# A change to a kernel

A Trainium2 kernel in Tile. Each change is traced through the code before it is run; then its result is given, and at the end why.

## The inputs

From the reference program:

~~~python
D_MODEL = 2048
BATCH = 1
SEQ = 512
DEPTH = 1
MIX_WIDTH = D_MODEL
CONV_CH = MIX_WIDTH // 2
CONV_GROUPS = 8
CONV_K = 31
GDN_HEAD_DIM = 128
GDN_V_HEADS = (MIX_WIDTH // 2) // GDN_HEAD_DIM
GDN_QK_HEADS = GDN_V_HEADS // 2
GDN_K_WIDTH = GDN_QK_HEADS * GDN_HEAD_DIM
GDN_V_WIDTH = GDN_V_HEADS * GDN_HEAD_DIM
SHORT_CONV_K = 4
CHUNK = 64
D_FF = ((8 * D_MODEL // 3 + 255) // 256) * 256
FFN_CONV_K = 3
EPS = 1e-6
IN_WIDTH = 2 * CONV_CH + 2 * GDN_K_WIDTH + 2 * GDN_V_WIDTH + 2 * GDN_V_HEADS
kernel_name = "hymba_style_conformer_conv_gated_deltanet_convffn"
_drawn_inputs = setup_inputs
def setup_inputs(seed: int = 0) -> dict:
    key = jax.random.key(seed)
    ks = jax.random.split(key, 24)
    L = DEPTH
    def nrm(k, shape, scale):
        return jax.random.normal(k, shape, jnp.float32) * scale
    dt = jnp.exp(jax.random.uniform(ks[10], (L, GDN_V_HEADS), jnp.float32,
                                    np.log(1e-3).astype(np.float32), np.log(1e-1).astype(np.float32)))
    return {
        "x": nrm(ks[0], (BATCH, SEQ, D_MODEL), 1.0),
        "mix_norm_g": 1.0 + nrm(ks[1], (L, D_MODEL), 0.02),
        "w_in": nrm(ks[2], (L, D_MODEL, IN_WIDTH), D_MODEL ** -0.5),
        "conv_dw_w": nrm(ks[3], (L, CONV_K, CONV_CH), CONV_K ** -0.5),
        "conv_dw_b": nrm(ks[4], (L, CONV_CH), 0.02),
        "conv_ln_g": 1.0 + nrm(ks[5], (L, CONV_CH), 0.02),
        "conv_ln_b": nrm(ks[6], (L, CONV_CH), 0.02),
        "conv_pw_w": nrm(ks[7], (L, CONV_CH, CONV_CH), CONV_CH ** -0.5),
        "conv_pw_b": nrm(ks[8], (L, CONV_CH), 0.02),
        "gdn_conv_w": nrm(ks[9], (L, SHORT_CONV_K, 2 * GDN_K_WIDTH + GDN_V_WIDTH), SHORT_CONV_K ** -0.5),
        "gdn_a_log": jnp.log(jax.random.uniform(ks[11], (L, GDN_V_HEADS), jnp.float32, 1.0, 16.0)),
        "gdn_dt_bias": dt + jnp.log(-jnp.expm1(-dt)),
        "gdn_norm_g": 1.0 + nrm(ks[12], (L, GDN_HEAD_DIM), 0.02),
        "w_out": nrm(ks[13], (L, MIX_WIDTH, D_MODEL), MIX_WIDTH ** -0.5),
        "ffn_norm_g": 1.0 + nrm(ks[14], (L, D_MODEL), 0.02),
        "w_up": nrm(ks[15], (L, D_MODEL, 2 * D_FF), D_MODEL ** -0.5),
        "ffn_conv_w": nrm(ks[16], (L, FFN_CONV_K, D_FF), FFN_CONV_K ** -0.5),
        "ffn_conv_b": nrm(ks[17], (L, D_FF), 0.02),
        "w_down": nrm(ks[18], (L, D_FF, D_MODEL), D_FF ** -0.5),
        "final_norm_g": 1.0 + nrm(ks[19], (D_MODEL,), 0.02),
    }
def setup_inputs(seed=0):
    import zlib
    import numpy as np
    out = dict(_drawn_inputs(seed))
    spreads = {}
    factors = {'mix_norm_g': 3.407,
     'conv_dw_b': 19.443,
     'conv_ln_g': 44.416,
     'conv_ln_b': 52.816,
     'conv_pw_b': 35.264,
     'gdn_norm_g': 7.378,
     'ffn_norm_g': 11.71,
     'ffn_conv_b': 16.857,
     'final_norm_g': 8.491}
    for name, (base, spread) in spreads.items():
        noise = np.random.default_rng([zlib.crc32(name.encode()), seed]).standard_normal(out[name].shape)
        drawn = base * np.exp(spread * noise) if base else spread * noise
        out[name] = __import__('jax').numpy.asarray(drawn.astype(out[name].dtype))
    for name, factor in factors.items():
        out[name] = (out[name] * factor).astype(out[name].dtype)
    return out
~~~

## The kernel

This version passes the check below. Parts that the changes do not touch are left out, as marked.

~~~python
import heapq
from collections import Counter, deque
from contextlib import ExitStack
from itertools import chain
import numpy as np
import concourse.bacc as _bacc
import concourse.bass as bass
import concourse.tile as tile
from concourse import mybir
from concourse._compat import with_exitstack
from concourse.bass_utils import run_bass_kernel_spmd
F32 = mybir.dt.float32
BF16 = mybir.dt.bfloat16
F32R = mybir.dt.float32r
AF = mybir.ActivationFunctionType
ALU = mybir.AluOpType
AX = mybir.AxisListType
P = 128
T = 512
NB = 4
D = 2048
KT = D // P
CH = 1024
NC = CH // P
NH = 8
NG = 4
DFF = 5632
NF = DFF // P
CHUNKS = 2
FC = NF // CHUNKS
FP = -(-FC // 4)
EPS = 1e-6
TAPS = 31
ORDER = [
# ... lines 35 to 38 left out
KH = KT // 2
PAIRS = [m for j in range(KH) for m in (j, j + KH)]
D_PRE, D_LEFT, D_RIGHT = 8, 38, 24
SPLIT_TILES = 1
BA_LAG = 3
WARM = 12
ENGINES = {getattr(mybir.EngineType, n) for n in ("PE", "DVE", "Activation", "Pool", "SP")}
COLS = [
    ("mix_g", KT), ("ffn_g", KT), ("fin_g", KT),
    ("dw_w", NC * TAPS), ("dw_b", NC), ("ln_g", NC), ("ln_b", NC), ("pw_b", NC),
    ("qkv_w", 16 * 4), ("norm_g", 1), ("fc_w", NF * 3), ("fc_b", NF),
    ("a_log", NH), ("dt_bias", NH),
]
OFF = {}
NP_ = 0
# ... lines 54 to 56 left out
CONSTS = [("ident", P), ("upper", P), ("strict", P), ("ones", P), ("m32", 64), ("sel", 16)]
COFF = {}
NCST = 0
for _n, _c in CONSTS:
    COFF[_n] = NCST
    NCST += _c
class Event:
    def __init__(self):
        self.done = False
        self.waiters = []
class Engine:
    def __init__(self, flow, name, eng):
        self.flow = flow
        self.name = name
        self.eng = eng
    def __getattr__(self, op):
        f = getattr(self.eng, op)
        def call(*args, **kw):
            names = ("out", "in_") if op in ("copy", "dma_start", "tensor_copy") else ("out",)
            kw.update(zip(names, args))
            args = args[len(names) :]
            out = kw["out"]
            ins = [v for k, v in kw.items() if k != "out" and hasattr(v, "tensor")]
            ins += [v for v in args if hasattr(v, "tensor")]
            self.flow.account(self.name, op, out, ins, kw)
            if op in ("memset", "iota"):
                return f(out, *args)
            return f(**kw) if not args else f(out, *args, **{k: v for k, v in kw.items() if k != "out"})
        return call
class Flow:
    SEM = 0.14
    LEAD = 0.5
    MARGIN = 0.5
    EARLY = 0.0
# ... lines 91 to 96 left out
        self.live = Counter()
# ... lines 98 to 106 left out
    def now(self):
        return self.clock["pe"]
    def tile(self, pool, shape, dt, tag, bufs, name):
        t = pool.tile(list(shape), dt, tag=tag, bufs=bufs, name=name)
        ring = self.rings.setdefault((id(pool), tag), [])
        key = self.key(t)
        if len(ring) == bufs:
            old = min((n for n in ring if n in self.freed), key=lambda n: self.last.get(n, 0.0), default=ring[0])
            ring.remove(old)
            self.avail[key] = self.last.get(old, 0.0)
        ring.append(key)
        return t
    def key(self, ap):
        n = ap.tensor.name
        return n if not n.startswith(("scr_d", "scr_n", "scr_o", "scr_y", "scr_a", "scr_x", "x2")) else (n, ap.offset)
    def account(self, eng, op, out, ins, kw):
# ... lines 123 to 172 left out
        for k in ki + [ko]:
            self.last[k] = max(self.last.get(k, 0.0), end)
    def spawn(self, gen, delay=0.0, event=None):
        ev = event or Event()
        self._push(self.now + delay, gen, ev)
        return ev
    def _push(self, t, gen, ev):
        heapq.heappush(self.heap, (t, self.seq, gen, ev))
        self.seq += 1
    def finish(self, ev):
        ev.done = True
        for w in ev.waiters:
            w[0] -= 1
            if w[0] == 0:
                self._push(self.now, w[1], w[2])
    def when(self, aps, early):
        t = 0.0
        for ap in aps:
            r, e = self.ready.get(self.key(ap), (0.0, None))
            t = max(t, r + self.SEM + 0.05 * (e == "pe"))
        return t - self.EARLY if early else t + self.MARGIN
# ... lines 194 to 227 left out
    def job(self, gen, front=False):
        (self.jobs.appendleft if front else self.jobs.append)([gen, 0.0])
    def tick(self):
        self.run()
        self.pump()
    def idle(self, cond):
        while not cond():
            t = self.now + 0.2
            if not self.jobs and self.heap:
                t = max(t, self.heap[0][0])
            elif not self.jobs:
                raise RuntimeError("nothing left to wait for")
            self.stall += t - self.now
            self.log.append((round(self.now, 1), round(t - self.now, 2), "idle"))
            self.clock["pe"] = t
            self.tick()
    def drain(self, events):
        self.idle(lambda: all(e.done for e in events))
    def settle(self, n):
        self.idle(lambda: len(self.jobs) <= n)
    def matmul(self, out, lhsT, rhs, start=True, stop=True):
        self.tensor.matmul(out=out, lhsT=lhsT, rhs=rhs, start=start, stop=stop)
    def transpose(self, out, in_, identity):
        self.tensor.transpose(out=out, in_=in_, identity=identity)
def N(*aps):
    return aps, False
def S(*aps):
    return aps, True
PSUM_NAMES = {
# ... lines 257 to 260 left out
def tile_trunk(ctx: ExitStack, tc: tile.TileContext, xT, w_k, w_ba, w_m, pw, w_out, w_up, w_down, par_d, cst_d, out):
    nc = tc.nc
    fl = Flow(nc)
    V, ACT, POOL, SP = fl.vector, fl.scalar, fl.gpsimd, fl.sync
    ctx.enter_context(tc.manual_schedule(engines=ENGINES))
    cpool = ctx.enter_context(tc.tile_pool(name="const", bufs=1))
    wpool = ctx.enter_context(tc.tile_pool(name="wts", bufs=1))
    actx, a2ctx, cctx, gctx = [ExitStack() for _ in range(4)]
    apools = [
        c.enter_context(tc.tile_pool(name=n, bufs=1, side="right", reuse_waits="tile"))
        for c, n in ((actx, "acts1"), (a2ctx, "acts2"))]
    bpool = cctx.enter_context(tc.tile_pool(name="conf", bufs=1, side="right"))
    gpool = gctx.enter_context(tc.tile_pool(name="gdn", bufs=1))
    acc_ps = ctx.enter_context(tc.tile_pool(name="acc_ps", bufs=1, space=bass.MemoryType.PSUM))
    misc_ps = ctx.enter_context(tc.tile_pool(name="misc_ps", bufs=1, space=bass.MemoryType.PSUM))
    dram = ctx.enter_context(tc.tile_pool(name="scratch", bufs=1, space=bass.MemoryType.DRAM))
    uid = [0]
    def nm(s):
        uid[0] += 1
        return f"{s}_{uid[0]}"
    def A(name, second=False):
        return fl.tile(apools[second], [P, T], F32R, "a", KT, nm(name))
    G_BUFS = {"kk": 8, "cv": 4, "qs": 2, "vb": 4, "qkd": 3, "qkm": 1, "o": 2, "oT": 1, "nL": 2, "s3": 3}
    C_BUFS = {"u": 5, "ca": 2, "cf": 3, "y": 1}
    def B(tag, name, dt=F32, shape=(P, T)):
        if tag in C_BUFS:
            return fl.tile(bpool, shape, dt, tag, C_BUFS[tag], nm(name))
        return fl.tile(gpool, shape, dt, tag, G_BUFS[tag], nm(name))
    def DE(name, shape):
        return fl.tile(gpool, shape, F32, "DE", 4, nm(name))
    def acc(name="acc"):
        fl.idle(lambda: fl.live["acc"] < 4)
        fl.live["acc"] += 1
        t = fl.tile(acc_ps, [P, T], F32, "acc", 4, nm(name))
        owner[t.tensor.name] = "acc"
        return t
    def misc(name="misc"):
        return fl.tile(misc_ps, [P, T], F32, "misc", 4, nm(name))
    def sm(name, cols, bufs=2, rows=P, pool=None):
        return fl.tile(pool or gpool, [rows, cols], F32, name, bufs, nm(name))
    owner = {}
    def alloc(tag, name, shape):
        fl.live[tag] += 1
        if tag == "misc":
            t = misc(name)
        elif tag == "acc":
            t = fl.tile(acc_ps, [P, T], F32, "acc", 4, nm(name))
        elif tag == "DE":
            t = DE(name, shape)
        elif tag == "s3":
            t = B(tag, name, shape=(P, 256))
        else:
            t = B(tag, name)
        owner[t.tensor.name] = tag
        return t
    def room(tag):
        return {"misc": 4, "acc": 4, "DE": 4, **G_BUFS, **C_BUFS}[tag] - fl.live[tag]
    queues = {}
    def turn(tag, n):
        q = queues.setdefault(tag, deque())
        me = object()
        q.append(me)
        while q[0] is not me or room(tag) < n:
            yield 0.2
        q.popleft()
    def G(tag, name, shape=None):
        yield from turn(tag, 1)
        return alloc(tag, name, shape)
    def G2(tag, *names):
        yield from turn(tag, len(names))
        return [alloc(tag, n, None) for n in names]
    def free(*tiles):
        for t in tiles:
            fl.live[owner.pop(t.tensor.name)] -= 1
            fl.freed.add(t.tensor.name)
    par = cpool.tile([P, NP_ - KT], F32, name="par")
    mix_g = cpool.tile([P, KT], F32, name="mix_g")
    cst = cpool.tile([P, NCST], F32, name="cst")
    ACT.dma_start(mix_g, par_d[:, 0:KT])
    def pc(n, i=0, w=1):
        return par[:, OFF[n] - KT + i : OFF[n] - KT + i + w]
    def cc(n, w):
        return cst[:, COFF[n] : COFF[n] + w]
# ... lines 344 to 349 left out
    mhalf = cpool.tile([P, 32], F32, name="mhalf")
    V.memset(mhalf, -0.5)
    warm = sm("warm", 4, 1, pool=cpool)
    ACT.copy(out=warm, in_=mhalf[:, 0:4])
    wz = cpool.tile([P, T], BF16, name="wz")
    V.memset(wz, 0.0)
    wps = misc("warm")
    for _ in range(WARM):
        fl.matmul(wps, lhsT=wz[:, 0:P], rhs=wz)
    def b4(ap):
        return ap.unsqueeze(1).to_broadcast([P, NB, P])
    def b4s(ap):
        return ap.unsqueeze(2).to_broadcast([P, NB, P])
    def v4(ap):
        return ap.rearrange("p (b c) -> p b c", b=NB)
    def blk(b):
        return slice(b * P, (b + 1) * P)
    def rsqrt_pow(src, cols, name, pool=None):
        r = sm(name, max(cols, NB), bufs=4, pool=pool)[:, 0:cols]
        POOL.tensor_tensor(out=r, in0=src, in1=mhalf[:, 0:cols], op=ALU.pow)
        return r
    plan, raws, pieces = [], [], deque()
    nsplit = [0, 0]
    up_done = []
    def load_next():
        i = len(raws)
        if i < (len(plan) if up_done else up_at + 3):
            src, n, step = plan[i]
            raw = fl.tile(wpool, [P, 1024], F32, "raw", 3, nm("wraw"))
            for o in range(0, n, n if i else step):
                e = o + (n if i else step)
                SP.dma_start(raw[:, o:e], src[:, o:e])
            raws.append(raw)
    def split_piece():
        i, o = nsplit
        if i >= len(plan):
            return
        if i == up_at + 2:
            have = len(pieces)
            for _ in up:
                if len(pieces) > have:
                    return
                yield
            nsplit[:] = [i + 1, 0]
            i, o = nsplit
        n, step = plan[i][1:]
        w = min(step, n - o)
        src = raws[i][:, o : o + w]
        if i >= len(plan) - 3 * SPLIT_TILES:
            hi, lo = DT("whi"), DT("wlo")
        else:
            hi = fl.tile(wpool, [P, 512], F32R, "hi", 4, nm("whi"))
            lo = fl.tile(wpool, [P, 512], F32R, "lo", 4, nm("wlo"))
        ACT.copy(out=hi[:, :w], in_=src)
        yield
        V.tensor_tensor(out=lo[:, :w], in0=src, in1=hi[:, :w].bitcast(F32), op=ALU.subtract)
        pieces.append((hi, lo))
        if o + w < n:
            nsplit[1] = o + w
        else:
            nsplit[:] = [i + 1, 0]
            load_next()
    def mm3(ps, whi, wlo, xhi, xlo, first, last):
        fl.matmul(ps, lhsT=whi, rhs=xhi, start=first, stop=False)
        fl.matmul(ps, lhsT=whi, rhs=xlo, start=False, stop=False)
        fl.matmul(ps, lhsT=wlo, rhs=xhi, start=False, stop=last)
        fl.tick()
    def mtile(xs, release=None):
        ps = acc()
        n = len(xs)
        k = 0
        while k < n:
            hi, lo = pieces.popleft()
            step = split_piece()
            for j in range(min(4, n - k, 8 - k % 8)):
                if xs[k] is None:
                    fl.idle(lambda: xs[k] is not None)
                sl = blk(j)
                mm3(ps, hi[:, sl], lo[:, sl], xs[k][0], xs[k][1], k == 0, k == n - 1)
                next(step, None)
                k += 1
                if release:
                    release(k - 1)
            for _ in step:
                pass
        return ps
    def half_tiles(xs, tiles, kept, half):
        ts = slice(half * 256, (half + 1) * 256)
        n = len(xs)
        for m in range(tiles):
            ps = acc()
            for k in range(n):
                if k % 4 == 0:
                    step = iter(())
                    if half == 0:
                        kept.append(pieces.popleft())
                        step = split_piece()
                hi, lo = kept[m * FP + k // 4]
                sl = blk(k % 4)
                mm3(ps[:, 0:256], hi[:, sl], lo[:, sl], xs[k][0][:, ts], xs[k][1][:, ts], k == 0, k == n - 1)
                next(step, None)
                if k % 4 == 3 or k == n - 1:
                    for _ in step:
                        pass
            yield ps
    def plan_tile(src, n):
        for o in range(0, n, 1024):
            plan.append((src[:, o : min(o + 1024, n)], min(1024, n - o), 512))
    def plan_all():
        for k in range(0, KT, 2):
            plan.append((w_k[:, k * 384 : (k + 2) * 384], 768, 384))
        for i in range(w_m.shape[0]):
            plan_tile(w_m[i], D)
        for m in PAIRS:
            plan_tile(w_out[m][:, 0:1024], 1024)
        for m in range(NC):
            plan_tile(pw[m], 1024)
        for m in PAIRS:
            plan_tile(w_out[m][:, 1024:2048], 1024)
        for i, j in ((0, 0), (1, 1), (1, 0)):
            plan_tile(w_up[i][:, j * 1024 : (j + 1) * 1024], 1024)
        for c in range(CHUNKS):
            for m in range(KT):
                plan_tile(w_down[c, m], FC * P)
    def split_scaled(src, g, name, alloc):
        hi = alloc(name + "h")
        lo = alloc(name + "l")
        ACT.activation(out=hi, in_=src, func=AF.Copy, scale=g)
        V.scalar_tensor_tensor(out=lo, in0=src, scalar=g, in1=hi.bitcast(F32), op0=ALU.mult, op1=ALU.subtract)
        return hi, lo
    def split_plain(src, name):
        hi = A(name + "h", True)
        lo = A(name + "l", True)
        ACT.copy(out=hi, in_=src)
        V.tensor_tensor(out=lo, in0=src, in1=hi.bitcast(F32), op=ALU.subtract)
        return hi, lo
    def add_square(src, total, alloc):
        if total is None:
            total = alloc("sqsum")
            ACT.activation(out=total, in_=src, func=AF.Square)
        else:
            sq = alloc("sq")
            ACT.activation(out=sq, in_=src, func=AF.Square)
            V.tensor_tensor(out=total, in0=total, in1=sq, op=ALU.add)
        return total
    def rms_rows(parts, blocks):
        yield N(*parts)
        ps = yield from G("misc", "stat")
        for b in blocks:
            for i, t in enumerate(parts):
                fl.matmul(
                    ps[:, b : b + 1], lhsT=t[:, blk(b)], rhs=ones[:, 0:1], start=i == 0, stop=i == len(parts) - 1)
        n, b0 = len(blocks), blocks[0]
        ms = sm("ms", NB, pool=cpool)
        V.tensor_scalar(out=ms[:, 0:n], in0=ps[:, b0 : b0 + n], scalar1=1.0 / D, scalar2=EPS, op0=ALU.mult, op1=ALU.add)
        free(ps)
        r = rsqrt_pow(ms[:, 0:n], n, "rstd", cpool)
# ... lines 507 to 511 left out
    def rms_stats(total, bcast):
        r, ps2 = yield from rms_rows([total], range(NB))
        ACT.copy(out=bcast, in_=ps2)
        free(ps2)
        return r
    def rstd_tile(name):
        return fl.tile(cpool, [P, T], F32, "rstdb", 1, name)
    rstd_bc = rstd_tile("rstd1_bc")
    scr_n = dram.tile([NH * NB, P, P], F32, name="scr_n")
    scr_d = dram.tile([NH, P, T], F32, name="scr_d")
    scr_y = dram.tile([NC, P, T], F32, name="scr_y")
    scr_o = dram.tile([NH, P, T], F32, name="scr_o")
    scr_x = dram.tile([KT, P, T], F32, name="scr_x")
    scr_a = dram.tile([NF, P, T], F32, name="scr_a")
    scr_s, scr_t, scr_e = [dram.tile([NH * NB, P, 32], F32, name=n) for n in ("scr_s", "scr_t", "scr_e")]
    def nrows(h):
        return scr_n[h * NB : (h + 1) * NB].rearrange("b i j -> i b j")
# ... lines 529 to 533 left out
    bah = [DE("bah", (P, 8, P)) for _ in range(2)]
    xtmp = lambda name: B("kk" if name == "x" else "vb", name)
    plan_all()
    up_at = len(plan) - 3 - CHUNKS * KT * 3
    xts = []
    def load_x():
        xs = B("kk", "x")
        SP.dma_start(xs, xT[len(xts)])
        xts.append(xs)
    def split_ba():
        POOL.memset(baw[:, KT * 16 :], 0.0)
        zpad = baw[:, KT * 16 : KT * 16 + 96].unsqueeze(1).to_broadcast([P, 8, 96])
        for i in range(2):
            src = baw[:, i * 128 : (i + 1) * 128].rearrange("p (k c) -> p k c", k=8)
            ACT.copy(out=bah[i][:, :, 0:16].bitcast(F32R), in_=src)
            V.tensor_tensor(out=bah[i][:, :, 16:32].bitcast(F32R), in0=src, in1=bah[i][:, :, 0:16], op=ALU.subtract)
            V.tensor_copy(bah[i][:, :, 32:P].bitcast(F32R), zpad)
    def ba_product(k):
        bw = bah[k // 8][:, k % 8, :].bitcast(F32R)
        fl.matmul(ba_ps, lhsT=bw, rhs=xg[k][0], start=k == 0, stop=False)
        fl.matmul(ba_ps, lhsT=bw, rhs=xg[k][1], start=False, stop=k == KT - 1)
    load_x()
    load_next()
    for _ in range(2):
# ... lines 558 to 564 left out
        for _ in range(1 if k else 2):
# ... lines 566 to 568 left out
        hi, lo = split_scaled(xs, mix_g[:, k : k + 1], "xg", lambda n: A(n, k >= KH))
# ... lines 570 to 588 left out
    for _ in range(2):
        for _ in split_piece():
            pass
    gt = {n: gpool.tile([P, w], F32, name=n) for n, w in (
        ("beta", 32), ("nbeta", 32), ("graw", 32), ("ea", NH), ("eg", 96), ("nbeg", 32), ("baT", 64))}
    beta, nbeta, graw, ea, eg, nbeg = [gt[n] for n in ("beta", "nbeta", "graw", "ea", "eg", "nbeg")]
    graw_h, graw_l = [gpool.tile([P, 32], F32R, name=n) for n in ("graw_h", "graw_l")]
    upper_r = gpool.tile([P, P], F32R, name="upper_r")
    ACT.copy(out=upper_r, in_=upper)
# ... lines 598 to 601 left out
        ACT.copy(out=ba_sb[0:32, :], in_=ba_ps[0:32, :])
# ... lines 603 to 618 left out
        V.scalar_tensor_tensor(out=sp[1], in0=ay, scalar=-1.0, in1=ay, op0=ALU.mult, op1=ALU.min)
# ... lines 620 to 645 left out
        for _ in horner():
            yield 0.2
        ACT.copy(out=graw_h, in_=graw)
        V.tensor_tensor(out=graw_l, in0=graw, in1=graw_h.bitcast(F32), op=ALU.subtract)
# ... lines 650 to 659 left out
        V.tensor_tensor(out=nbeg, in0=nbeta, in1=eg[:, 0:32], op=ALU.mult)
    def conv_silu(ps, ti, name, tag=None):
        yield S(ps)
        raw, a = yield from G2("cv", name + "r", name + "a")
        V.tensor_tensor(out=raw, in0=ps, in1=rstd_bc, op=ALU.mult)
# ... lines 665 to 681 left out
    def inv_norm(sq, mul, name):
        yield S(sq)
        a = sm("l2a", NB)
        V.tensor_reduce(out=a, in_=v4(sq), op=ALU.add, axis=AX.X)
        V.tensor_scalar(out=a, in0=a, scalar1=EPS, scalar2=mul, op0=ALU.add, op1=ALU.mult)
        return rsqrt_pow(a, NB, name)
    def transpose4(src):
        yield N(src)
        ps = yield from G("misc", "tr")
        for b in range(NB):
            fl.transpose(out=ps[:, blk(b)], in_=src[:, blk(b)], identity=ident)
        return ps
# ... lines 694 to 709 left out
        V.tensor_tensor(out=v4(kt), in0=v4(tp), in1=b4s(rk), op=ALU.mult)
# ... lines 711 to 713 left out
        ACT.copy(out=kTg, in_=tp2)
# ... lines 715 to 728 left out
        V.tensor_tensor(out=v4(kkm), in0=v4(kk), in1=b4(strict), op=ALU.mult)
# ... lines 730 to 757 left out
        fl.spawn(dec_out(g, decs), event=dec_ev[g])
# ... lines 759 to 763 left out
    def dec_out(g, decs):
        for i in range(2):
            tp3 = yield from transpose4(decs[i])
            yield S(tp3)
            ACT.copy(out=decs[i], in_=tp3)
            SP.dma_start(scr_d[2 * g + i], decs[i])
            free(tp3, decs[i])
    def inversion(chains):
        POOL.memset(ti_, 0.0)
        POOL.memset(ti_.rearrange("p i j -> p (i j)")[:, 0 : 1024 : 33], 1.0)
        yield chains
        yield S(ls)
        fl.job(inversion_steps(), True)
    def inversion_steps():
        tmp = yield from G("qkm", "invt")
        for j in range(31):
            n, w = 31 - j, j + 1
            tv = tmp[:, 0 : n * w].rearrange("p (a b) -> p a b", b=w)
            V.tensor_tensor(
                out=tv, in0=ls[:, j + 1 :, j : j + 1].to_broadcast([P, n, w]),
                in1=ti_[:, j : j + 1, 0:w].to_broadcast([P, n, w]), op=ALU.mult)
            V.tensor_tensor(out=ti_[:, j + 1 :, 0:w], in0=ti_[:, j + 1 :, 0:w], in1=tv, op=ALU.add)
            yield 1
        free(tmp)
        fl.spawn(store_inverse(), event=inv_ev)
    def store_inverse():
        yield S(ti_)
        SP.dma_start(flat(scr_t), ti_.rearrange("p i j -> p (i j)"))
        ACT.copy(out=ls, in_=ti_.rearrange("p i j -> p j i"))
        SP.dma_start(flat(scr_e), ls.rearrange("p i j -> p (i j)"))
        fl.live["DE"] -= 2
# ... lines 795 to 832 left out
        V.tensor_tensor(out=y3(yt), in0=y3(y), in1=m32.unsqueeze(1).to_broadcast([P, NB, 64]), op=ALU.mult)
# ... lines 834 to 838 left out
        V.tensor_tensor(out=bc, in0=bc, in1=e1[:, 0:256].rearrange("p (b x c) -> p b x c", b=NB, x=2), op=ALU.add)
# ... lines 840 to 845 left out
        ACT.copy(out=d2[0:64], in_=d2p[0:64, 0:256])
        for b in range(NB):
            fl.matmul(y2p[0:64, q64(b)], lhsT=nl[:, b * P : b * P + 64], rhs=Em[:, b * P + 64 : (b + 1) * P])
        ACT.copy(out=y2[0:64], in_=y2p[0:64, 0:256])
# ... lines 850 to 855 left out
        ACT.copy(out=v4(Em)[0:64, :, 64:P], in_=y3(e2)[0:64])
# ... lines 857 to 874 left out
        V.tensor_tensor(out=v4(qkm), in0=v4(qk), in1=b4(upper), op=ALU.mult)
# ... lines 876 to 890 left out
    def v_task(h, ps):
        vs = yield from conv_silu(ps, 8 + h, "v")
        tp = yield from transpose4(vs)
        free(vs)
        t = yield from G("vb", "vb")
        yield S(tp)
        V.tensor_tensor(out=v4(t), in0=v4(tp), in1=b4s(beta[:, h * NB : (h + 1) * NB]), op=ALU.mult)
        free(tp)
        vb[h] = t
# ... lines 900 to 989 left out
        V.tensor_tensor(out=sg, in0=pgate, in1=rstd_bc, op=ALU.mult)
# ... lines 991 to 996 left out
        V.tensor_tensor(out=u, in0=pval[0], in1=rstd_bc, op=ALU.mult)
        free(pval[0])
        yield S(sg)
        V.tensor_tensor(out=u, in0=u, in1=sg, op=ALU.mult)
# ... lines 1001 to 1048 left out
        V.tensor_tensor(out=zs, in0=ps, in1=rstd_bc, op=ALU.mult)
# ... lines 1050 to 1057 left out
        V.tensor_tensor(out=zs, in0=zs, in1=ot, op=ALU.mult)
# ... lines 1059 to 1062 left out
        hi, lo = A("obh"), A("obl")
        yield S(zs)
        ACT.copy(out=hi, in_=zs)
        yield S(hi)
        V.tensor_tensor(out=lo, in0=zs, in1=hi.bitcast(F32), op=ALU.subtract)
# ... lines 1068 to 1070 left out
    def in_done(k):
        if k < KH:
            fl.live["a"] -= 2
    def in_tile():
        left[0] -= 1
        return mtile(xg, None if left[0] else in_done)
# ... lines 1077 to 1106 left out
    opool = octx.enter_context(tc.tile_pool(name="mix", bufs=1, reuse_waits="tile"))
    yhl = [None] * NC
    def y_task(c):
        yield [ln_ev[c]]
        yield S(scr_y[c])
        y = B("cf", "yr")
        SP.dma_start(y, scr_y[c])
        yield S(y)
        yhl[c] = split_plain(y, "y")
    y_ev = [fl.spawn(y_task(c)) for c in range(NC)]
    for m in PAIRS:
        t = fl.tile(opool, [P, T], F32, "xo", 4, nm("xo"))
        SP.dma_start(t, xT[m])
        ps = mtile(obhl)
        V.tensor_tensor(out=t, in0=t, in1=ps, op=ALU.add)
# ... lines 1122 to 1125 left out
    for m in range(NC):
        ps = mtile(yhl)
        hi, lo = A("ah"), A("al")
        ACT.activation(out=hi, in_=ps, func=AF.Identity, bias=pc("pw_b", m))
        V.scalar_tensor_tensor(
            out=lo, in0=ps, scalar=pc("pw_b", m), in1=hi.bitcast(F32), op0=ALU.add, op1=ALU.subtract)
        free(ps)
        ahl.append((hi, lo))
# ... lines 1134 to 1136 left out
    xpool = xctx.enter_context(tc.tile_pool(name="operands", bufs=1, reuse_waits="tile"))
    tpool = tctx.enter_context(tc.tile_pool(name="halves", bufs=1, side="right", reuse_waits="tile"))
    XT = [fl.tile(xpool, [P, 4, T], F32R, "xt", KH, nm("xt")) for _ in range(KH)]
    XB = [fl.tile(xpool, [P, 3, T], F32R, "xb", KH, nm("xb")) for _ in range(KH)]
    HT = T // 2
    def v2(ap):
        return ap.rearrange("p (a b) -> p a b", b=HT)
    def operands(j, xa, xb):
        h = fl.tile(tpool, [P, 2 * T], F32, "h", 2, nm("h"))
        for i, x in enumerate((xa, xb)):
            ACT.activation(out=h[:, i * T : (i + 1) * T], in_=x, func=AF.Copy, scale=pc("ffn_g", j + i * KH))
        fl.live["xv"] -= 2
        yield S(h)
        d = fl.tile(tpool, [P, 2 * T], F32, "d", 2, nm("d"))
        b, xt = XB[j], XT[j]
        ACT.copy(out=b[:, 0, 0:HT], in_=h[:, 0:HT])
        ACT.copy(out=b[:, 1:3, 0:HT], in_=v2(h[:, T:]))
        V.tensor_tensor(
            out=v2(d[:, 0:T]), in0=h.rearrange("p (a b) -> p a b", b=T)[:, :, HT:T], in1=v2(h[:, 0:T]),
            op=ALU.subtract)
        yield S(b)
        V.tensor_tensor(out=b[:, 0, HT:T], in0=h[:, 0:HT], in1=b[:, 0, 0:HT].bitcast(F32), op=ALU.subtract)
        V.tensor_tensor(out=d[:, T : T + HT], in0=h[:, T + HT :], in1=d[:, 0:HT], op=ALU.subtract)
        V.tensor_tensor(out=b[:, 1:3, HT:T], in0=v2(h[:, T:]), in1=b[:, 1:3, 0:HT].bitcast(F32), op=ALU.subtract)
        V.tensor_tensor(out=d[:, T + HT :], in0=h[:, T : T + HT], in1=d[:, T : T + HT], op=ALU.subtract)
        yield S(d)
        ACT.copy(out=xt[:, :, 0:HT], in_=v2(d))
        yield S(xt)
        V.tensor_tensor(out=xt[:, :, HT:T], in0=v2(d), in1=xt[:, :, 0:HT].bitcast(F32), op=ALU.subtract)
    xvs = []
    def load_xv():
        if len(xvs) < KT:
            fl.idle(lambda: fl.live["xv"] < 6)
            fl.live["xv"] += 1
            xvs.append(fl.tile(tpool, [P, T], F32, "xv", 6, nm("xv")))
            SP.dma_start(xvs[-1], scr_x[PAIRS[len(xvs) - 1]])
    def S2(name):
        pool, bufs = (xpool, 1) if name == "sqsum" else (tpool, 2)
        return fl.tile(pool, [P, T], F32, name, bufs, nm(name))
    load_xv()
    total = None
    op_ev = []
    for i, m in enumerate(PAIRS):
        load_xv()
        ps = mtile(ahl)
        t = xvs[i]
        V.tensor_tensor(out=t, in0=t, in1=ps, op=ALU.add)
        free(ps)
        SP.dma_start(scr_x[m], t)
        total = add_square(t, total, S2)
        if i % 2:
            op_ev.append(fl.spawn(operands(i // 2, xvs[i - 1], t)))
    rstd2 = rstd_tile("rstd2_bc")
    fl.drain(op_ev)
    fl.spawn(rms_stats(total, rstd2))
    tctx.close()
    actx.close()
    dpre = ctx.enter_context(tc.tile_pool(name="down0", bufs=1, side="right", reuse_waits="tile"))
    upool = uctx.enter_context(tc.tile_pool(name="up", bufs=1, side="right", reuse_waits="tile"))
    dpools = [(dpre, D_PRE)]
    def U(tag, bufs, w=T, dt=F32):
        return fl.tile(upool, [P, w], dt, tag, bufs, nm(tag))
    def up_products():
        blocks = {}
        def load(f, *names):
            for n in names:
                if f == NF:
                    if n in (11, 22):
                        up_done.append(True)
                        load_next()
                    continue
                i, j = n // 10 - 1, n % 10 - 1
                if n in (11, 22):
                    t = fl.tile(wpool, [P, 1024], F32, "raw", 3, nm("wraw"))
                else:
                    t = U("uraw", 3, 1024)
                SP.dma_start(t, w_up[2 * f + i][:, j * 1024 : (j + 1) * 1024])
                blocks[f, n] = t
        def split(t):
            for o in (0, 512):
                if o:
                    hi, lo = U("uhi", 4, 512, F32R), U("ulo", 4, 512, F32R)
                else:
                    hi, lo = [fl.tile(wpool, [P, 512], F32R, n, 4, nm("w" + n)) for n in ("hi", "lo")]
                src = t[:, o : o + 512]
                ACT.copy(out=hi, in_=src)
                yield
                V.tensor_tensor(out=lo, in0=src, in1=hi.bitcast(F32), op=ALU.subtract)
                pieces.append((hi, lo))
                yield
        blocks.update({(0, n): raws[up_at + i] for i, n in enumerate((11, 22, 21))})
        load(0, 12)
        for f in range(NF):
            a11, a22, a21, a12 = [blocks.pop((f, n)) for n in (11, 22, 21, 12)]
            if f:
                load(f + 1, 11)
                yield from split(a11)
                yield from split(a22)
            load(f + 1, 21)
            V.tensor_tensor(out=a22, in0=a21, in1=a22, op=ALU.add)
            yield
            V.tensor_tensor(out=a21, in0=a11, in1=a21, op=ALU.subtract)
            yield
            yield from split(a21)
            if f == 0:
                load(1, 11)
            load(f + 1, 12)
            yield from split(a22)
            V.tensor_tensor(out=a22, in0=a22, in1=a11, op=ALU.subtract)
            yield
            load(f + 1, 22)
            yield from split(a22)
            yield from split(a12)
            V.tensor_tensor(out=a12, in0=a12, in1=a22, op=ALU.subtract)
            yield
            yield from split(a12)
        load_next()
    up = up_products()
    def bank(tag, name):
        fl.idle(lambda: room(tag) > 0)
        return alloc(tag, name, None)
    def up_out(f, s1, bx, by, bz, bv, ev2, ev3):
        yield S(bx)
        s2 = U("s2", 2, HT)
        V.tensor_tensor(out=s2, in0=s1, in1=bx[:, HT:T], op=ALU.add)
        free(bx)
        u = U("u34", 2)
        V.tensor_tensor(out=v2(u), in0=s2.unsqueeze(1).to_broadcast([P, 2, HT]), in1=v2(by), op=ALU.add)
        g = U("g", 2, 2 * T)
        V.tensor_tensor(out=g[:, T + HT :], in0=u[:, HT:T], in1=by[:, 0:HT], op=ALU.add)
        free(by)
        yield [ev2]
        yield S(bv)
        V.tensor_tensor(out=g[:, 0:HT], in0=s1, in1=bv[:, 0:HT], op=ALU.add)
        free(bv)
        yield [ev3]
        yield S(bz)
        V.tensor_tensor(out=g[:, HT : T + HT], in0=u, in1=bz, op=ALU.add)
        free(bz)
        raw = U("fg", 2)
        V.tensor_tensor(out=raw, in0=g[:, 0:T], in1=rstd2, op=ALU.mult)
        yield S(raw)
        a = U("fa", 2)
        ACT.activation(out=a, in_=raw, func=AF.Identity, scale=pc("fc_w", f * 3 + 2), bias=pc("fc_b", f))
        yield S(a)
        for s in (1, 2):
            V.scalar_tensor_tensor(
                out=a[:, s:], in0=raw[:, : T - s], scalar=pc("fc_w", f * 3 + 2 - s), in1=a[:, s:],
                op0=ALU.mult, op1=ALU.add)
        yield S(a)
        ACT.activation(out=a, in_=a, func=AF.Silu)
        yield S(a)
        V.tensor_tensor(out=a, in0=a, in1=g[:, T:], op=ALU.mult)
        yield S(a)
        SP.dma_start(scr_a[f], a)
    dhl = [None] * NF
    def DT(name):
        for pool, n in dpools:
            if fl.live[id(pool)] < n:
                fl.live[id(pool)] += 1
                t = fl.tile(pool, [P, T], F32R, "d", n, nm(name))
                owner[t.tensor.name] = id(pool)
                return t
    def d_room():
        return sum(n - fl.live[id(pool)] for pool, n in dpools)
    def act_split(f, hi, lo):
        yield S(lo)
        ACT.copy(out=hi, in_=lo.bitcast(F32))
        yield S(hi)
        V.tensor_tensor(out=lo, in0=lo.bitcast(F32), in1=hi.bitcast(F32), op=ALU.subtract)
        dhl[f] = (hi, lo)
    def act_loads(fs):
        for f in fs:
            while d_room() < 2:
                yield 0.2
            yield [out_ev[f]]
            yield S(scr_a[f])
            hi, lo = DT("dh"), DT("dl")
            SP.dma_start(lo.bitcast(F32), scr_a[f])
            fl.spawn(act_split(f, hi, lo))
    out_ev = []
    for f in range(NF):
        bx, by = bank("acc", "bx"), bank("acc", "by")
        bz, bv = bank("misc", "bz"), bank("misc", "bv")
        ev2, ev3 = Event(), Event()
        if f == NF - 1:
            early = fl.spawn(act_loads(range(D_PRE // 2)))
        for n, (b, c, x) in enumerate((
                (bx, 0, [t[:, 0] for t in XB]), (bz, HT, [t[:, 3] for t in XT]), (by, HT, [t[:, 1] for t in XT]),
                (by, 0, [t[:, 0] for t in XT]), (bx, HT, [t[:, 2] for t in XT]), (bv, 0, [t[:, 1] for t in XB]),
                (bz, 0, [t[:, 2] for t in XB]))):
            for k in range(KH):
                if k % 4 == 0:
                    hi, lo = pieces.popleft()
                    steps = 1 + (n < 2) * ((f == 0) - (f == NF - 1))
                    step = chain(*[split_piece() for _ in range(steps)])
                sl = blk(k % 4)
                mm3(
                    b[:, c : c + HT], hi[:, sl], lo[:, sl], x[k][:, 0:HT], x[k][:, HT:T],
                    k == 0, k == KH - 1)
                next(step, None)
                if k % 4 == 3:
                    for _ in step:
                        pass
            if n == 0:
                s1 = U("s1", 2, HT)
                ACT.copy(out=s1, in_=bx[:, 0:HT])
            elif n == 4:
                out_ev.append(fl.spawn(up_out(f, s1, bx, by, bz, bv, ev2, ev3)))
            elif n == 5:
                fl.finish(ev2)
        fl.finish(ev3)
    fl.drain([early])
    xctx.close()
    dleft = ctx.enter_context(tc.tile_pool(name="down1", bufs=1, reuse_waits="tile"))
    x2g = [dleft.tile([P, 4, T], F32, tag="x2", bufs=KT // 4, name=nm("x2")) for _ in range(KT // 4)]
    x2 = [x2g[m // 4][:, m % 4, :] for m in range(KT)]
    dpools.append((dleft, D_LEFT))
    def second_half():
        yield [*out_ev]
        uctx.close()
        dpools.append((ctx.enter_context(tc.tile_pool(name="down2", bufs=1, side="right", reuse_waits="tile")), D_RIGHT))
        lpool.append(dpools[-1][0])
    lpool = []
    def L(name):
        return fl.tile(lpool[0], [P, T], F32, "lt", 4, nm(name))
    def d_free(f):
        free(*dhl[f])
    fl.spawn(second_half())
    fl.spawn(act_loads(range(D_PRE // 2, NF)))
    class View:
        def __init__(self, c):
            self.c = c
        def __len__(self):
            return FC
        def __getitem__(self, k):
            return dhl[self.c * FC + k]
    def load_x2(m):
        if m < KT:
            SP.dma_start(x2[m], scr_x[m])
    def down_add(m, ps, ts):
        t = L("dt")
        V.tensor_tensor(out=t[:, ts], in0=ps, in1=rstd2[:, ts], op=ALU.mult)
        V.tensor_tensor(out=x2[m][:, ts], in0=x2[m][:, ts], in1=t[:, ts], op=ALU.add)
    def down(c, m):
        ps = mtile(View(c), (lambda k: d_free(c * FC + k)) if m == KT - 1 else None)
        fl.idle(lambda: bool(lpool))
        down_add(m, ps, slice(0, T))
        free(ps)
# ... lines 1386 to 1395 left out
    last = View(1)
    def finish(half, sq):
        ts = slice(half * 256, (half + 1) * 256)
        _, ps2 = yield from rms_rows([total, sq], (2 * half, 2 * half + 1))
        for g, a, b in [(0, 0, 2), (0, 2, 4)] + [(g, 0, 4) for g in range(1, KT // 4)]:
            for m in range(4 * g + a, 4 * g + b):
                while fl.clock["dve"] > fl.now + 0.3:
                    yield 0.1
                V.tensor_tensor(out=x2[m][:, ts], in0=x2[m][:, ts], in1=ps2[:, 0:256], op=ALU.mult)
            SP.dma_start(
                out[4 * g + a : 4 * g + b].rearrange("m p t -> p m t")[:, :, ts], x2g[g][:, a:b, ts])
        free(ps2)
    kept, done = [], []
    for half in range(2):
        ts = slice(half * 256, (half + 1) * 256)
        for i, ps in enumerate(half_tiles(last, SPLIT_TILES, kept, half)):
            m = KT - SPLIT_TILES + i
            down_add(m, ps[:, 0:256], ts)
# ... lines 1414 to 1417 left out
            if i < SPLIT_TILES - 1:
                V.tensor_tensor(out=total[:, ts], in0=total[:, ts], in1=sq[:, ts], op=ALU.add)
        done.append(fl.spawn(finish(half, sq)))
    fl.drain(done)
    return fl
def _tiles(w, kt):
    k, n = w.shape
    return np.ascontiguousarray(w.reshape(kt, P, n // P, P).transpose(2, 1, 0, 3).reshape(n // P, P, kt * P))
def _constants():
    c = np.zeros((P, NCST), np.float32)
    i = np.arange(P)
    c[:, COFF["ident"] : COFF["ident"] + P] = np.eye(P)
    c[:, COFF["upper"] : COFF["upper"] + P] = i[:, None] <= i[None, :]
    c[:, COFF["strict"] : COFF["strict"] + P] = i[:, None] > i[None, :]
    c[:, COFF["ones"] : COFF["ones"] + P] = 1.0
    n = np.concatenate([np.arange(32, 64), np.arange(96, 128)])
    c[:, COFF["m32"] : COFF["m32"] + 64] = (i[:, None] // 64 == n[None, :] // 64) & (i[:, None] % 64 < 32)
    c[0:32, COFF["sel"] : COFF["sel"] + 16] = np.concatenate([np.eye(16), np.eye(16)])
    return c
def kernel(**inputs):
    a = {k: np.asarray(v) for k, v in inputs.items()}
    def cols(v, n):
        return v.reshape(n, P).T
# ... lines 1441 to 1460 left out
    def put(n, v):
        par[:, OFF[n] : OFF[n] + v.shape[1]] = v
# ... lines 1463 to 1474 left out
    put("a_log", np.tile(a["gdn_a_log"], (P, 1)))
    put("dt_bias", np.tile(a["gdn_dt_bias"], (P, 1)))
# ... lines 1477 to 1482 left out
    aps = [nc.dram_tensor(k, v.shape, mybir.dt.from_np(v.dtype), kind="ExternalInput").ap() for k, v in arrays.items()]
    o = nc.dram_tensor("out_0_dram", (KT, P, T), F32, kind="ExternalOutput").ap()
    with tile.TileContext(nc) as tc:
        global FLOW
        FLOW = tile_trunk(tc, *aps, o)
# ... lines 1488 to 1493 left out
~~~

## The check

Each version is built for the chip and then run in the instruction-level simulator with its race detector on. The run must end, and the outputs must be finite and agree with the reference within bounds. A version can fail by a data race, a semaphore race, a deadlock, NaN or inf, wrong values, a read of memory that it has not written, or a refusal by the build. The simulator fills memory that was never written with NaN and refuses most reads of bytes that still belong to an earlier tile. Tile gives a tile its slot at its first write; tiles of one tag take their slots in the order in which the code first writes them, while other ready work may be reordered; a deadlock over slots is found when the kernel is built. The race detector takes semaphore waits and drains, with what follows from them, as order. Queue order serves between TensorE's matmuls and transposes, except in the row-tile case below; on another engine it does not order a compute instruction's write after an earlier compute instruction's read, whatever the distance. It also counts as data races, when nothing orders them, two engines on one PSUM bank and 32-partition quadrant, reads included; two matmuls from different row tiles of one tiling mode into one bank and quadrant; and two Pool instructions in which different Q7 cores both read or both write the same 16 partitions, the cores being counted from each operand's start partition. A wait on an engine's compute instruction covers its earlier compute instructions. Most reads of SBUF or PSUM bytes last written under another tensor's name are refused, padding included.

## Change 1, to the kernel above

~~~diff
--- before.py
+++ after.py
@@ -466,7 +466,7 @@
             plan_tile(pw[m], 1024)
         for m in PAIRS:
             plan_tile(w_out[m][:, 1024:2048], 1024)
-        for i, j in ((0, 0), (1, 1), (1, 0)):
+        for i, j in ((0, 0), (1, 1), (0, 1)):
             plan_tile(w_up[i][:, j * 1024 : (j + 1) * 1024], 1024)
         for c in range(CHUNKS):
             for m in range(KT):
@@ -1212,64 +1212,77 @@
                     t = U("uraw", 3, 1024)
                 SP.dma_start(t, w_up[2 * f + i][:, j * 1024 : (j + 1) * 1024])
                 blocks[f, n] = t
-        def split(t):
-            for o in (0, 512):
-                if o:
-                    hi, lo = U("uhi", 4, 512, F32R), U("ulo", 4, 512, F32R)
-                else:
-                    hi, lo = [fl.tile(wpool, [P, 512], F32R, n, 4, nm("w" + n)) for n in ("hi", "lo")]
-                src = t[:, o : o + 512]
-                ACT.copy(out=hi, in_=src)
+        pend = deque()
+        def cast(t, o):
+            if o:
+                hi, lo = U("uhi", 4, 512, F32R), U("ulo", 4, 512, F32R)
+            else:
+                hi, lo = [fl.tile(wpool, [P, 512], F32R, n, 4, nm("w" + n)) for n in ("hi", "lo")]
+            src = t[:, o * 512 : o * 512 + 512]
+            ACT.copy(out=hi, in_=src)
+            pend.append((src, hi, lo))
+        def low():
+            src, hi, lo = pend.popleft()
+            V.tensor_tensor(out=lo, in0=src, in1=hi.bitcast(F32), op=ALU.subtract)
+            pieces.append((hi, lo))
+        def combine(out, a, b, op=ALU.subtract):
+            V.tensor_tensor(out=out, in0=a, in1=b, op=op)
+        blocks.update({(0, n): raws[up_at + i] for i, n in enumerate((11, 22, 12))})
+        load(0, 21)
+        def steps(f, a11, a22, a12, a21):
+            def start():
+                load(f + 1, 21)
+                if f:
+                    load(f + 1, 11)
+            def s2():
+                combine(a22, a22, a11)
+                load(f + 1, 22 if f else 11)
+            return [
+                (a11, start, None), (a22, None, lambda: combine(a22, a21, a22, ALU.add)),
+                (a12, lambda: combine(a21, a11, a21), None), (a22, None, s2),
+                (a21, lambda: combine(a12, a12, a22), lambda: load(f + 1, 12)),
+                (a22, None, None if f else lambda: load(1, 22)), (a12, None, None)]
+        then = None
+        for f in range(NF):
+            units = steps(f, *[blocks.pop((f, n)) for n in (11, 22, 12, 21)])
+            if f == 0:
+                units[0][1]()
+                units[1][2]()
                 yield
-                V.tensor_tensor(out=lo, in0=src, in1=hi.bitcast(F32), op=ALU.subtract)
-                pieces.append((hi, lo))
-                yield
-        blocks.update({(0, n): raws[up_at + i] for i, n in enumerate((11, 22, 21))})
-        load(0, 12)
-        for f in range(NF):
-            a11, a22, a21, a12 = [blocks.pop((f, n)) for n in (11, 22, 21, 12)]
-            if f:
-                load(f + 1, 11)
-                yield from split(a11)
-                yield from split(a22)
-            load(f + 1, 21)
-            V.tensor_tensor(out=a22, in0=a21, in1=a22, op=ALU.add)
-            yield
-            V.tensor_tensor(out=a21, in0=a11, in1=a21, op=ALU.subtract)
-            yield
-            yield from split(a21)
-            if f == 0:
-                load(1, 11)
-            load(f + 1, 12)
-            yield from split(a22)
-            V.tensor_tensor(out=a22, in0=a22, in1=a11, op=ALU.subtract)
-            yield
-            load(f + 1, 22)
-            yield from split(a22)
-            yield from split(a12)
-            V.tensor_tensor(out=a12, in0=a12, in1=a22, op=ALU.subtract)
-            yield
-            yield from split(a12)
+                units = units[2:]
+            for t, *acts in units:
+                for o in (0, 1):
+                    cast(t, o)
+                    yield
+                    if len(pend) > 1:
+                        low()
+                    if then:
+                        then()
+                        yield
+                    then = acts[o]
+        low()
         load_next()
     up = up_products()
     def bank(tag, name):
         fl.idle(lambda: room(tag) > 0)
         return alloc(tag, name, None)
-    def up_out(f, s1, bx, by, bz, bv, ev2, ev3):
+    def up_out(f, s1, bx, by, bz, bv, ev2, ev3, ev4):
+        yield [ev2]
+        yield S(bv)
+        g = U("g", 2, 2 * T)
+        V.tensor_tensor(out=g[:, 0:HT], in0=s1, in1=bv[:, 0:HT], op=ALU.add)
+        free(bv)
+        yield [ev3]
         yield S(bx)
         s2 = U("s2", 2, HT)
         V.tensor_tensor(out=s2, in0=s1, in1=bx[:, HT:T], op=ALU.add)
         free(bx)
+        yield S(s2)
         u = U("u34", 2)
         V.tensor_tensor(out=v2(u), in0=s2.unsqueeze(1).to_broadcast([P, 2, HT]), in1=v2(by), op=ALU.add)
-        g = U("g", 2, 2 * T)
         V.tensor_tensor(out=g[:, T + HT :], in0=u[:, HT:T], in1=by[:, 0:HT], op=ALU.add)
         free(by)
-        yield [ev2]
-        yield S(bv)
-        V.tensor_tensor(out=g[:, 0:HT], in0=s1, in1=bv[:, 0:HT], op=ALU.add)
-        free(bv)
-        yield [ev3]
+        yield [ev4]
         yield S(bz)
         V.tensor_tensor(out=g[:, HT : T + HT], in0=u, in1=bz, op=ALU.add)
         free(bz)
@@ -1318,17 +1331,17 @@
     for f in range(NF):
         bx, by = bank("acc", "bx"), bank("acc", "by")
         bz, bv = bank("misc", "bz"), bank("misc", "bv")
-        ev2, ev3 = Event(), Event()
+        ev2, ev3, ev4 = Event(), Event(), Event()
         if f == NF - 1:
             early = fl.spawn(act_loads(range(D_PRE // 2)))
         for n, (b, c, x) in enumerate((
-                (bx, 0, [t[:, 0] for t in XB]), (bz, HT, [t[:, 3] for t in XT]), (by, HT, [t[:, 1] for t in XT]),
-                (by, 0, [t[:, 0] for t in XT]), (bx, HT, [t[:, 2] for t in XT]), (bv, 0, [t[:, 1] for t in XB]),
+                (bx, 0, [t[:, 0] for t in XB]), (bz, HT, [t[:, 3] for t in XT]), (bv, 0, [t[:, 1] for t in XB]),
+                (by, 0, [t[:, 0] for t in XT]), (by, HT, [t[:, 1] for t in XT]), (bx, HT, [t[:, 2] for t in XT]),
                 (bz, 0, [t[:, 2] for t in XB]))):
             for k in range(KH):
                 if k % 4 == 0:
                     hi, lo = pieces.popleft()
-                    steps = 1 + (n < 2) * ((f == 0) - (f == NF - 1))
+                    steps = 1 + (2 * n + k // 4 < 3) * ((f == 0) - (f == NF - 1))
                     step = chain(*[split_piece() for _ in range(steps)])
                 sl = blk(k % 4)
                 mm3(
@@ -1341,11 +1354,13 @@
             if n == 0:
                 s1 = U("s1", 2, HT)
                 ACT.copy(out=s1, in_=bx[:, 0:HT])
-            elif n == 4:
-                out_ev.append(fl.spawn(up_out(f, s1, bx, by, bz, bv, ev2, ev3)))
+                out_ev.append(fl.spawn(up_out(f, s1, bx, by, bz, bv, ev2, ev3, ev4)))
+            elif n == 2:
+                fl.finish(ev2)
             elif n == 5:
-                fl.finish(ev2)
-        fl.finish(ev3)
+                fl.finish(ev3)
+            elif n == 6:
+                fl.finish(ev4)
     fl.drain([early])
     xctx.close()
     dleft = ctx.enter_context(tc.tile_pool(name="down1", bufs=1, reuse_waits="tile"))
~~~

### Trace

1. Hunks, in order.
 - `plan_all`: the third up entry becomes `(0, 1)` instead of `(1, 0)`. It is one tile of tag `raw`, 3 slots.
 - `up_products`: `split` gives way to `cast`, `low`, `pend`, `combine` and `steps`. Tags touched are `raw` (3), `uraw` (3), `hi`/`lo` (4) and `uhi`/`ulo` (4).
 - `up_out`: `bv` is taken first, then `bx`/`by`, then `bz`; `ev4` is added. Tags are `g`, `s2` and `u34`.
 - Product table: `bv` moves to n=2, `by` to n=3 and 4, `bx` HT to n=5. The extra `split_piece` calls become 3 instead of 4, plus at f=0 and minus at f=NF-1.
 - Events: `ev2` after n=2, `ev3` after n=5, `ev4` after n=6; `up_out` is spawned at n=0.

2. Does plan entry `(0, 1)` match its name? In `load`, n=12 gives i=0, j=1, and the raws are named `(11, 22, 12)`. `load(0, 21)` fetches `w_up[1][:, 0:1024]`. It agrees.

3. Do weights and operands pair up? The units are a11, a22, a12, a22 (S1), a21, a22 (S2), a12. The products are bx/XB0, bz/XT3, bv/XB1, by0/XT0, byHT/XT1, bxHT/XT2, bz0/XB2. The old table gave XT1 the weight a11-a21, XT0 the weight a21+a22, XT2 the weight S1-a11, XB1 the weight a12 and XB2 the weight a12-S2. All seven pairs are the same.

4. Can a `combine` overwrite a half still pending? `then` runs after the next cast and its `low`.
 - From f=1 on, S1 is written after `cast(a12,0)` and low(a22,1).
 - a21 is rewritten after S1 has read it.
 - `s2` runs after `cast(a21,0)` and low(a22,1).
 - a12 is rewritten while only a21's half is pending.
 Every value is read before it changes.

5. Do the raw slots close?
 - At f=0, raw holds 11, 22, 12. `load(1,11)` follows `s2`, a11's last read. `load(1,22)` follows low(S2,1).
 - At f=1, `start` takes 12(0)'s slot, whose last low ran at unit 0, o=0. `load(2,21)` takes 21(0)'s slot, `load(2,12)` takes 21(1)'s and `load(2,22)` takes 11(1)'s.
 - At f=43 the three calls of `load_next` take 22(42), 11(43) and 22(43).
 Each reused tile has had its last reader written.

6. PSUM groups. In `by` the first half's group ends at n=3 before n=4 starts. `bx` 0 ends at n=0 and `bx` HT starts at n=5. `bz` HT ends at n=1. By the Trainium skill's PSUM page a first matmul clears the bank's bits, not its data, so finished halves survive. In `up_out`, `bv` is read after `ev2`, `bx` and `by` after `ev3` (`by` complete at n=4), and `bz` after `ev4`. The values hold.

7. How many pieces stand ahead? Before the up phase two calls of `split_piece` precede, and each pop pairs with one call: while piece p is in use, p+2 is made. Number the up pieces 0..615.
 - p=0 makes 2,3; p=1 makes 4,5; p=2 makes 6,7; after that p makes p+5.
 - Each call yields one piece, because `for _ in up` returns at the first yield after a `low()`.
 - Casts reach p+7, which takes the slot of p-1.
 - Exception at the start: pieces 0..3 all use `hi`, so cast 8 during p=2 takes piece 2's slot after only its first mm3. The remaining mm3s of piece 2 use XT tiles finished by `fl.drain(op_ev)`, so the Activation engine waits and TensorE goes on. No cycle is shown here.

8. The end of the generator, f=43, base 602.
 - p=601 makes 606. p=602, 603 and 604 make nothing. p=605 makes 607, so p+2 again.
 - The call at p=611 makes 613: it runs low(613), finds `then` None, casts 615 and returns with 614 and 615 pending.
 - The call at p=612 runs low(614), finds `then` None, leaves all three loops, runs the trailing `low()` for 615, then `load_next()`, and ends without a yield.
 - `for _ in up` therefore finishes without its `return`. `split_piece` falls through to `nsplit[:] = [i + 1, 0]` and makes 616 too.
 One call gave three pieces. The old `split` yielded after its last append, so its count stayed at one.

9. Is that surplus of two absorbed? No later line skips a call: `mtile` pops one and calls `split_piece` once. From p=612 on, p makes p+4. In the down phase every piece uses tag `hi`/`lo` with 4 slots. In use at p are p, p+1, p+2 and p+3; new piece p+4 is a fifth.
 - 616 takes 608's slot, 617 takes 610's, 618 takes 612's and 619 takes 614's, all finished.
 - 620, made during p=616, must take 616's own slot.

10. Does that only delay, or close a cycle? In `mtile`, mm3 for j=0 is followed by `next(step)`, which emits `ACT.copy(out=hi...)` for p+4. That copy waits for all matmuls of piece p, including j=1..3 written later. Piece 616 uses xs[0..3], made early by `act_loads(range(D_PRE // 2))`, so it gets through.

11. Piece 617 uses k=4..7. Those operands come from `act_loads(range(D_PRE // 2, NF))`, spawned just before `down(0, 0)`.
 - Their tiles lie in `dleft`, opened after `xctx.close()`, so the loads are written only after the up matmuls.
 - Each is 256 KiB, about 0.7 us at the HBM rate plus about 2 us fixed, with 512 KiB weight tiles beside them. One mm3 at 512 columns is about 0.65 us.
 - So `fl.idle(lambda: xs[k] is not None)` is met at k=5..7 after cast 621 was emitted at k=4.
 - `act_split` then puts `ACT.copy(out=hi, in_=lo.bitcast(F32))` for operand 5, 6 or 7 behind cast 621 on the Activation queue.
 The order is fixed by `manual_schedule(engines=ENGINES)`, and that queue is strict FIFO by the Trainium skill's TensorE page.
 - Cast 621 waits for 617's slot, hence for the matmul with xs[7]. That matmul waits for the `act_split` copy, which stands behind cast 621.
 This is a cycle. The Vector `lo` subtraction repeats it on the other queue. Should 617 escape, the next pieces up to k=21 offer it again while operands are arriving.

12. Remaining places. `DT("whi")` has 70 tiles against 44 + 12 live, so two pieces earlier is harmless. `g`, `s2` and `u34` keep 2 slots with one `up_out` per f nearly in sequence. The hidden bodies of `run` and `pump` set exact emission times, so step 11 rests on printed sizes and rates.

13. Weighing. The algebra, the banks and the raw tiles hold. The fault is the generator's end, which leaves two surplus pieces, so a four-slot tag needs five slots while operand splits queue behind the blocked cast. The forecast is a slot deadlock, found when the kernel is built.

Verdict before the run: it deadlocks (chance of passing: 22 in 100).

### Result

The version deadlocked.

~~~text
DeadlockException: Deadlock detected!
Tile whi_3380_18687 (needed by I-18689, InstTensorCopy from kernel.py::84) is waiting for a slot of tag 'hi' of pool 'wts' (bufs=4); all of that tag's slots are held by whi_3324_18542, whi_3327_18560, whi_3330_18578, whi_3334_18599.
Tile wraw_3382_18694 (needed by I-18695, InstDMACopy from kernel.py::84) is waiting for a slot of tag 'raw' of pool 'wts' (bufs=3); all of that tag's slots are held by wraw_3321_18524, wraw_3326_18549, wraw_3333_18588.
If the tiles on a line above must be live at the same time, raise bufs= for their tag or give some of them another tag.
  line 1500, in kernel: with tile.TileContext(nc) as tc:
~~~

## Trying a fix

Steps 8 to 11 found it: surplus pieces 615 and 616 leave whi_3324 (617) to whi_3334 (620) holding all four `hi` slots against whi_3380 (621); wraw_3382 waits behind it. A repair can return one piece per call at the generator's end, with yields around the trailing `low()`.

~~~diff
--- before.py
+++ after.py
@@ -1261,5 +1261,7 @@
                         yield
                     then = acts[o]
+        yield
         low()
+        yield
         load_next()
     up = up_products()
~~~

The call at p=612 now returns with 614, p=613 with 615, and p=614 ends the generator and makes 616, so the down phase runs two pieces ahead and three of four `hi` slots serve, as in the passing version. The last `load_next()` moves two calls later, still before its raw tile is read. Remaining risk: a race or wrong value in the reordered up phase, which the deadlock hid; the traced algebra and banks make that small. Chance of passing: 85 in 100.

The patched version passed the check.

The patched version passed, which confirms for the check that spreading the last pieces over three calls cures the fault; it was not run on a chip. It keeps the change and gives up only the accidental burst. The forecast's "two pieces ahead" and "three of four `hi` slots" are likely false: three ahead, with all four slots used. Its calls at p=612, 613 and 614 are then p=611, 612 and 613. The starting count lies in left-out lines. Neither `yield` was tested alone.

## Why change 1 failed

A new tile of the four-slot tag `hi` waits until the matmuls of the tile in its slot are done. By `manual_schedule(engines=ENGINES)` each engine issues its instructions in the order written, so a blocked cast also blocks each operand split written after it. The old `split` protected these lines: it yielded after its last append, so the caller returned before the generator ended.

On a chip. The build stops while the instructions are being ordered, so no program exists and nothing reaches a chip.

The trace in hindsight. Step 8 decided it, correcting step 7's "Each call yields one piece": the last call yields three. The result settles the slot cycle that step 11 reached, and the pass of the patched version bears it out.

The distance is one short. Step 7's "p+2 is made" is likely p+3. The ids fit that: the 45 between whi_3334 and whi_3380 have room for the four x2 tiles, while between whi_3330 and whi_3334 only 3332 is left over beside a wlo and wraw_3333. So 620 came before the down phase.

The steady "p makes p+5" of step 7 is then p+6. Its casts then reach p+8, which takes the slot of p itself, and its cast 8 comes during p=1; no cycle follows there, because the operands of the up phase are finished. Step 8's calls move one piece earlier, so that the burst comes at p=611 and not at p=612. Step 9's "p makes p+4" is then p+5, and "620, made during p=616" belongs to p=615. Its "all finished" fails for 619, which is made during p=614 and takes 614's own slot, and its "every piece uses tag `hi`/`lo`" overlooks the last tile's `DT` pieces. Step 10's copy is the one for p+5, and it waits for the matmuls of p+1, not of p. Step 11's "cast 621 was emitted at k=4" should be k=0, still against the slot of 617, so operand 4 can stand behind it too. Step 7's starting count and the emission times behind step 11 rested on left-out lines.

To carry over. When a generator that supplies pieces is restructured to hold work pending, count what its last call returns, including the fall-through of the caller. Compare the resulting lookahead with the slots of the tag and with operand work queued behind the next cast.
